# A change to a kernel

A Trainium2 kernel in raw Bass. Each change is traced through the code before it is run; then its result is given, and at the end why.

## The inputs

From the reference program:

~~~python
D_MODEL = 1024
BATCH = 1
SEQ = 512
DEPTH = 2
N_MEM = 256
N_MIXERS = 2
N_GLA = (DEPTH + 1) // 2
N_CONV = DEPTH // 2
GLA_HEADS = 4
GLA_DK = 128
GLA_DV = 256
GLA_QK = GLA_HEADS * GLA_DK
GLA_V = GLA_HEADS * GLA_DV
GLA_GATE_RANK = 16
GLA_GATE_NORM = 16.0
GLA_CHUNK = 64
CONV_CH = D_MODEL
CONV_WIDTH = 31
MEM_HEADS = 4
MEM_DH = 128
MEM_W = MEM_HEADS * MEM_DH
D_FF = 2816
ALPHA = (2 * DEPTH) ** 0.25
BETA = (8 * DEPTH) ** -0.25
LN_EPS = 1e-5
RMS_EPS = 1e-6
GLA_IN = 2 * GLA_QK + 2 * GLA_V + GLA_GATE_RANK + MEM_W
GLA_OUT_IN = GLA_V + MEM_W
CONV_IN = 2 * CONV_CH + MEM_W
CONV_OUT_IN = CONV_CH + MEM_W
kernel_name = "hybrid_gla_conformer_deepnorm_memory"
_drawn_inputs = setup_inputs
def setup_inputs(seed: int = 0) -> dict:
    key = jax.random.key(seed)
    ks = jax.random.split(key, 20)
    nrm = lambda k, shape, s: jax.random.normal(k, shape, jnp.float32) * s
    return {
        "x": nrm(ks[0], (BATCH, SEQ, D_MODEL), 1.0),
        "mem": nrm(ks[1], (BATCH, N_MEM, D_MODEL), 1.0),
        "ln_g": 1.0 + nrm(ks[2], (DEPTH, 3, D_MODEL), 0.01),
        "ln_b": nrm(ks[3], (DEPTH, 3, D_MODEL), 0.01),
        "ffn1_w_gu": nrm(ks[4], (DEPTH, D_MODEL, 2 * D_FF), D_MODEL ** -0.5),
        "ffn1_w_down": nrm(ks[5], (DEPTH, D_FF, D_MODEL), BETA * D_FF ** -0.5),
        "ffn2_w_gu": nrm(ks[6], (DEPTH, D_MODEL, 2 * D_FF), D_MODEL ** -0.5),
        "ffn2_w_down": nrm(ks[7], (DEPTH, D_FF, D_MODEL), BETA * D_FF ** -0.5),
        "mem_w_kv": nrm(ks[8], (DEPTH, D_MODEL, 2 * MEM_W), D_MODEL ** -0.5),
        "gla_w_in": nrm(ks[9], (N_GLA, D_MODEL, GLA_IN), D_MODEL ** -0.5),
        "gla_w_gate2": nrm(ks[10], (N_GLA, GLA_GATE_RANK, GLA_QK), GLA_GATE_RANK ** -0.5),
        "gla_b_gate": nrm(ks[11], (N_GLA, GLA_QK), 0.01),
        "gla_g_onorm": 1.0 + nrm(ks[12], (N_GLA, GLA_DV), 0.01),
        "gla_w_out": nrm(ks[13], (N_GLA, GLA_OUT_IN, D_MODEL), BETA * GLA_OUT_IN ** -0.5),
        "conv_w_in": nrm(ks[14], (N_CONV, D_MODEL, CONV_IN), D_MODEL ** -0.5),
        "conv_w_dw": nrm(ks[15], (N_CONV, CONV_WIDTH, CONV_CH), CONV_WIDTH ** -0.5),
        "conv_b_dw": nrm(ks[16], (N_CONV, CONV_CH), 0.01),
        "conv_ln_g": 1.0 + nrm(ks[17], (N_CONV, CONV_CH), 0.01),
        "conv_ln_b": nrm(ks[18], (N_CONV, CONV_CH), 0.01),
        "conv_w_out": nrm(ks[19], (N_CONV, CONV_OUT_IN, D_MODEL), BETA * CONV_OUT_IN ** -0.5),
    }
def setup_inputs(seed=0):
    import zlib
    import numpy as np
    out = dict(_drawn_inputs(seed))
    spreads = {}
    factors = {'gla_w_gate2': 3.108,
     'gla_b_gate': 24.252,
     'gla_g_onorm': 55.629,
     'conv_b_dw': 8.0,
     'conv_ln_g': 53.668,
     'conv_ln_b': 54.165,
     'mem': 3.328,
     'mem_w_kv': 3.24}
    for name, (base, spread) in spreads.items():
        noise = np.random.default_rng([zlib.crc32(name.encode()), seed]).standard_normal(out[name].shape)
        drawn = base * np.exp(spread * noise) if base else spread * noise
        out[name] = __import__('jax').numpy.asarray(drawn.astype(out[name].dtype))
    for name, factor in factors.items():
        out[name] = (out[name] * factor).astype(out[name].dtype)
    return out
~~~

## The kernel

This version passes the check below. Parts that the changes do not touch are left out, as marked.

~~~python
from contextlib import ExitStack
import concourse.bass as bass
from concourse import mybir
ALU = mybir.AluOpType
ACT = mybir.ActivationFunctionType
F32 = mybir.dt.float32
F32R = mybir.dt.float32r
I32 = mybir.dt.int32
AX_X = mybir.AxisListType.X
P = 128
SEQ = 512
D = 1024
DK = D // P
# ... lines 14 to 41 left out
FFN_N = [8, 70, 108, 168]
GLA_N, GLA_OUT_N = 46, 62
CONV_N, CONV_OUT_N = 146, 160
DIAG_N = CONV_N + 10
# ... lines 46 to 50 left out
LN_FFN = [0, 2, 3, 6]
LN_GLA_OUT, LN_CONV, LN_CONV_OUT = 1, 4, 5
# ... lines 53 to 56 left out
def build(nc, a, out):
    kv_dram = nc.dram_tensor("kv_scratch", (DEPTH, P, 2048), F32, kind="Internal").ap()
    with ExitStack() as ctx:
# ... lines 60 to 69 left out
        xhi = sb("xhi", [P, DK, SEQ], F32R)
# ... lines 71 to 73 left out
        whi = sb("whi", [P, 2, 8, 256], F32R)
# ... lines 75 to 102 left out
        _, states, att0 = views(
            ("q_k", [P, 8, SEQ], F32), ("states", [P, 2, 7, 256], F32), ("att0", [P, TB, P], F32))
        _, r_act, _, y_lo, y_hi = views(
            ("q_k2", [P, 8, SEQ], F32), ("r_act", [P, 8, SEQ], F32), ("mo_qm", [P, 12, SEQ], F32),
            ("y_lo", [P, 8, SEQ], F32R), ("y_hi", [P, 8, SEQ], F32R))
        conv_in, qm_c, mo_hi_c, mo_lo_c, kv_c, pp_c, c_lo, cin_hi, cin_lo = views(
            ("conv_in", [P, DK, PAD + SEQ], F32), ("qm_c", [P, HEADS, SEQ], F32),
            ("mo_hi_c", [P, HEADS, SEQ], F32R), ("mo_lo_c", [P, HEADS, SEQ], F32R),
            ("kv_c", [P, 2048], F32), ("pp_c", [P, 2048], F32), ("c_lo", [P, DK, SEQ], F32R),
            ("cin_hi", [P, 2, PAD + SEQ], F32R), ("cin_lo", [P, 2, PAD + SEQ], F32R))
        c_hi, = views(("c_hi", [P, DK, SEQ], F32R))
# ... lines 114 to 124 left out
        bank = [ctx.enter_context(nc.psum_tensor(f"bank{i}", [P, SEQ], F32)) for i in range(8)]
# ... lines 126 to 128 left out
        hi_ready, lo_ready, w_used = sem("hi_ready"), sem("lo_ready"), sem("w_used")
# ... lines 130 to 135 left out
        y_even, y_evac, res_done, u0_ready, u_acc, q_acc, sq_done = (
            sem(n) for n in ("y_even", "y_evac", "res_done", "u0_ready", "u_acc", "q_acc", "sq_done"))
# ... lines 138 to 140 left out
        centred, normed, affine_done, x_hi_ready, x_ready = (
            sem(n) for n in ("centred", "normed", "affine_done", "x_hi_ready", "x_ready"))
# ... lines 143 to 152 left out
        rms_mm, rms_var, rms_rs, rms_diag, rms_bcast, y_scaled, y_ready, y_hi_done, y_done, gla_masks = (
            sem(n) for n in ("rms_mm", "rms_var", "rms_rs", "rms_diag", "rms_bcast", "y_scaled",
                             "y_ready", "y_hi_done", "y_done", "gla_masks"))
# ... lines 156 to 161 left out
        def _(sp):
            def load(n, s, src, free=None):
                if not isinstance(n, int) or n >= 2:
                    sp.wait_ge(lo_ready, n - 1 if free is None else free)
# ... lines 166 to 168 left out
            def ffn(f):
# ... lines 170 to 172 left out
                n0 = FFN_N[f]
# ... lines 174 to 214 left out
            n = GLA_N
# ... lines 216 to 219 left out
            sp.wait_ge(x_ready, 8 * (LN_FFN[0] + 2))
# ... lines 221 to 225 left out
            out_proj(a["gla_w_out"][0], GLA_OUT_N)
# ... lines 227 to 229 left out
            n = CONV_N
# ... lines 231 to 235 left out
            sp.wait_ge(x_ready, 8 * (LN_FFN[2] + 2))
# ... lines 237 to 241 left out
            out_proj(a["conv_w_out"][0], CONV_OUT_N, free=DIAG_N)
# ... lines 243 to 250 left out
        def _(pool):
            def split_lo(n, s, kc=8, width=256, after_dve=False):
                pool.wait_ge(hi_ready, n + 1)
                if after_dve:
                    pool.wait_ge(lo_ready, n)
                nc.gpsimd.tensor_tensor(wlo[:, s, 0:kc, 0:width], raw[:, s, 0:kc, 0:width],
                                        whi[:, s, 0:kc, 0:width].bitcast(F32), ALU.subtract).then_inc(lo_ready, 1)
            def lo_of_x(ln, lo, hi):
                if ln >= 0 and ln != LN_CONV:
                    rsqrt(ln)
                for k in range(DK):
# ... lines 262 to 264 left out
                    nc.gpsimd.tensor_tensor(lo[:, k, :], u[:, k, :], hi[:, k, 0:SEQ].bitcast(F32),
                                            ALU.subtract).then_inc(x_ready, 1)
# ... lines 267 to 269 left out
            def ffn(f):
                n0 = FFN_N[f]
# ... lines 272 to 288 left out
            nc.gpsimd.affine_select(out=ident[:, :], in_=ident[:, :], compare_op=ALU.not_equal, fill=1.0,
                                    base=0, pattern=[[-1, P]], channel_multiplier=1).then_inc(consts, 1)
# ... lines 291 to 295 left out
            lo_of_x(-1, xlo, xhi)
# ... lines 297 to 300 left out
            split_lo(GLA_N, 0, 8, P)
            lo_of_x(LN_FFN[0], xlo, xhi)
# ... lines 303 to 305 left out
            nc.gpsimd.affine_select(out=m, in_=m, compare_op=ALU.is_ge, fill=0.0, base=0,
# ... lines 307 to 309 left out
            split_lo(GLA_N + 2, 0, after_dve=True)
            split_lo(GLA_N + 3, 1, 8, P)
            with pool.Fori(0, 5) as i:
                split_lo(GLA_N + 4 + 2 * i, 0)
                split_lo(GLA_N + 5 + 2 * i, 1)
            split_lo(GLA_N + 14, 0)
            pool.wait_ge(rms_var, 1)
            nc.gpsimd.tensor_tensor(rms_r, rms_v, minus_half, ALU.pow).then_inc(rms_rs, 1)
            split_lo(GLA_N + 15, 1)
            with pool.Fori(0, 2) as q:
                for c in range(4):
                    split_lo(GLA_OUT_N + 4 * q + c, c % 2, (A_K, A_K, B_K, B_K)[c])
            split_lo(FFN_N[1], 0)
            lo_of_x(LN_GLA_OUT, xlo, xhi)
            ffn(1)
            split_lo(FFN_N[2], 0)
            lo_of_x(LN_FFN[1], xlo, xhi)
            ffn(2)
            split_lo(CONV_N, 0)
            lo_of_x(LN_FFN[2], xlo, xhi)
# ... lines 330 to 335 left out
            n0 = CONV_N
# ... lines 337 to 351 left out
            def diag_lo(g):
# ... lines 353 to 360 left out
                last.then_inc(lo_ready, 1)
# ... lines 362 to 366 left out
            for c in range(3):
                split_lo(CONV_OUT_N + c, c % 2, (A_K, A_K, B_K)[c])
            rsqrt(LN_CONV)
            split_lo(CONV_OUT_N + 3, 1, B_K)
            lo_of_x(LN_CONV, c_lo, c_hi)
            for c in range(4):
                split_lo(CONV_OUT_N + 4 + c, c % 2, (A_K, A_K, B_K, B_K)[c])
            split_lo(FFN_N[3], 0)
            lo_of_x(LN_CONV_OUT, xlo, xhi)
            ffn(3)
            rsqrt(LN_FFN[3])
        @block.scalar
        def _(act):
            def split_hi(turn, s, kc=8, width=256, late=False):
# ... lines 381 to 383 left out
                if not isinstance(n, int) or n >= 2:
                    act.wait_ge(w_used, n - 1)
# ... lines 386 to 389 left out
                nc.scalar.copy(whi[:, s, 0:kc, 0:width], raw[:, s, 0:kc, 0:width]).then_inc(hi_ready, 1)
            def ffn_pair(f, i, nxt):
                t0 = FFN_N[f] // 2
                act.wait_ge(w_used, FFN_N[f] + 2 * i + 1)
# ... lines 394 to 398 left out
                act.wait_ge(w_used, FFN_N[f] + 2 * i + 2)
# ... lines 400 to 418 left out
            def down_pair(f, p, last=False):
                t0 = (FFN_N[f] + FK) // 2 + 2 * p
# ... lines 421 to 424 left out
                if isinstance(p, int) and p == 0:
                    shift_copy(LN_FFN[f])
                squares(LN_FFN[f], p)
                split_hi(t0 + 2, 1, 8 if last else DOWN_K[1], P if last and f == 0 else 256, late=f == 3)
            def out_proj(ln, n0):
                for q in range(2):
# ... lines 431 to 433 left out
                    if ln == LN_GLA_OUT or q:
# ... lines 435 to 462 left out
            def norm(ln, hi=xhi):
                affine(ln, hi, ROW_G + LN_ROW[ln] * DK, ROW_B + LN_ROW[ln] * DK)
            def ffn(f):
# ... lines 466 to 473 left out
                if f < 3:
                    norm(LN_FFN[f])
# ... lines 476 to 496 left out
            def x_part(k0):
                for k in range(k0, k0 + 4):
# ... lines 499 to 501 left out
                    nc.scalar.copy(xhi[:, k, :], u[:, k, :]).then_inc(x_hi_ready, 1)
# ... lines 503 to 509 left out
            for n in range(8):
                act.wait_ge(w_used, n + 1)
# ... lines 512 to 535 left out
            t0, n0 = GLA_N // 2, GLA_N
            act.dma_start(w_gate2, a["gla_w_gate2"][0]).then_inc(gate_w_loaded, 16)
            def step(j, kc=8, width=256):
                act.wait_ge(w_used, GLA_N + j + 1)
# ... lines 540 to 607 left out
            for j in range(4):
# ... lines 609 to 611 left out
                for k in (range(0, 4) if j == 2 else range(4, 8) if j == 3 else ()):
                    if k == 6:
                        split_hi(GLA_OUT_N // 2 + 1, 0, B_K)
                    act.wait_ge(y_ready, k + 1)
                    nc.scalar.copy(y_hi[:, k, :], u[:, k, :]).then_inc(y_hi_done, 1)
            out_proj(LN_GLA_OUT, GLA_OUT_N)
            ffn(1)
            ffn(2)
            t0 = CONV_N // 2
            def conv_step(j, kc=8):
                act.wait_ge(w_used, CONV_N + j + 1)
                split_hi(t0 + (j + 2) // 2, j % 2, kc)
            def diag_hi(g):
                act.wait_ge(w_used, DIAG_N + g - 1)
                for j in range(TAPS_K[g]):
                    for t in range(2):
                        w = w_tap_hi[:, t * WIDTH + 8 * g + j:t * WIDTH + 8 * g + j + 1].bitcast(F32)
                        last = nc.scalar.activation(whi[:, g % 2, j, t * P:(t + 1) * P], ident[:, :], ACT.Copy, scale=w)
# ... lines 630 to 651 left out
            shift_copy(LN_CONV)
# ... lines 653 to 662 left out
            act.wait_ge(w_used, DIAG_N)
# ... lines 664 to 667 left out
            squares(LN_CONV, 0)
            diag_hi(2)
            probs_back(1, 2)
            squares(LN_CONV, 1)
# ... lines 672 to 674 left out
            split_hi(CONV_OUT_N // 2, 0, A_K)
            probs_back(1, 3)
            split_hi(CONV_OUT_N // 2, 1, A_K)
# ... lines 678 to 682 left out
            squares(LN_CONV, 2)
            split_hi(CONV_OUT_N // 2 + 1, 0, B_K)
            squares(LN_CONV, 3)
            split_hi(CONV_OUT_N // 2 + 1, 1, B_K)
            affine(LN_CONV, c_hi, ROW_CG, ROW_CB, ACT.Silu)
            out_proj(LN_CONV_OUT, CONV_OUT_N)
            ffn(3)
            ln = LN_FFN[3]
# ... lines 691 to 704 left out
        def _(dve):
            def split_lo(n, s, kc=8, width=256):
                dve.wait_ge(hi_ready, n + 1)
                if n:
                    dve.wait_ge(lo_ready, n)
                nc.vector.tensor_tensor(wlo[:, s, 0:kc, 0:width], raw[:, s, 0:kc, 0:width],
                                        whi[:, s, 0:kc, 0:width].bitcast(F32), ALU.subtract).then_inc(lo_ready, 1)
            def ffn_pair(f, i):
                for t in range(2):
                    dve.wait_ge(w_used, FFN_N[f] + 2 * i + 2)
# ... lines 715 to 742 left out
            def residual_pair(ln, p, n_used, coef, b0=0, last=False):
                for t in range(2):
# ... lines 745 to 756 left out
                    if RES_PER[ln] == 2:
                        nc.vector.scalar_tensor_tensor(out=blk(u, d), in0=blk(xhi[:, :, :].bitcast(F32), d), scalar=ALPHA,
                                                       in1=blk(u, d), op0=ALU.mult, op1=ALU.add).then_inc(res_done, 1)
                        dve.wait_ge(res_done, res + 2)
                    if t == 0:
                        dve.wait_ge(y_even, EVEN_BASE[ln] + p + 1)
                    else:
                        dve.wait_ge(w_used, n_used)
# ... lines 765 to 782 left out
            def diagonals(to, values, done):
                for b in range(TB):
                    last = diagonal(to, values, b)
                last.then_inc(done, 1)
# ... lines 787 to 814 left out
            def ffn(f):
# ... lines 816 to 818 left out
                residual_ffn(LN_FFN[f], FFN_N[f] + FK)
                norm(LN_FFN[f])
# ... lines 821 to 852 left out
            split_lo(GLA_N + 1, 1, 8, P)
            dve.wait_ge(x_ready, 8 * (LN_FFN[0] + 2))
# ... lines 855 to 935 left out
            for h in range(HEADS):
# ... lines 937 to 945 left out
                for k in (2 * h, 2 * h + 1):
                    dve.wait_ge(y_hi_done, k + 1)
                    nc.vector.tensor_tensor(y_lo[:, k, :], u[:, k, :], y_hi[:, k, :].bitcast(F32),
                                            ALU.subtract).then_inc(y_done, 1)
            residual_out(LN_GLA_OUT, GLA_OUT_N)
            norm(LN_GLA_OUT)
            split_lo(FFN_N[1] + 1, 1)
            ffn(1)
            split_lo(FFN_N[2] + 1, 1)
            ffn(2)
            split_lo(CONV_N + 1, 1)
# ... lines 957 to 959 left out
                    for t in range(2):
                        c = 2 * i + t
                        src = conv_in[:, c, j:j + SEQ]
                        w = w_dw[:, c * WIDTH + j:c * WIDTH + j + 1]
                        if j == 0:
                            nc.vector.tensor_scalar(u[:, c, :], src, w, prm[:, ROW_BDW + c:ROW_BDW + c + 1],
                                                    ALU.mult, ALU.add).then_inc(taps_done, 1)
                        else:
                            dve.wait_ge(taps_done, 2 * WIDTH * i + 2 * (j - 1) + t + 1)
                            nc.vector.scalar_tensor_tensor(out=u[:, c, :], in0=src, scalar=w, in1=u[:, c, :],
                                                           op0=ALU.mult, op1=ALU.add).then_inc(taps_done, 1)
                    for step, *which in between.get(j, ()):
                        step(*which)
            def take_out_shift(i):
                for t in range(2):
                    d = 2 * i + t
                    if d == 0:
                        take_shift(LN_CONV)
                        continue
                    nc.vector.tensor_tensor(u[:, d, :], u[:, d, :], shift, ALU.subtract).then_inc(y_evac, 1)
                    if d < DK - 1:
                        add_sum(LN_CONV, d)
            def add_squares(i):
                if i:
                    add_square(LN_CONV, 2 * i, 0)
                if i < 3:
                    add_square(LN_CONV, 2 * i + 1, 1)
            dve.wait_ge(x_ready, 8 * (LN_FFN[2] + 2))
            dve.wait_ge(conv_pad, 1)
            taps(0, {27: [(maxima, 1, 0)], 30: [(normalise, 1, 0)]})
            dve.wait_ge(taps_done, 2 * WIDTH)
            dve.sem_inc(y_evac, 1)
            taps(1, {3: [(probs_back, 1, 0)], 14: [(mo_lo_part, 1, 0), (maxima, 1, 1)], 17: [(normalise, 1, 1)],
                     23: [(probs_back, 1, 1)]})
            dve.wait_ge(taps_done, 4 * WIDTH)
            mo_lo_part(1, 1)
            maxima(1, 2)
            take_out_shift(0)
            take_out_shift(1)
            normalise(1, 2)
            taps(2, {4: [(probs_back, 1, 2), (add_squares, 0)], 10: [(add_squares, 1), (mo_lo_part, 1, 2), (maxima, 1, 3)],
                     13: [(normalise, 1, 3)], 20: [(probs_back, 1, 3)], 23: [(mo_lo_part, 1, 3)]})
            dve.wait_ge(taps_done, 6 * WIDTH)
            take_out_shift(2)
            dve.wait_ge(conv_evac, 22)
            take_out_shift(3)
            add_squares(2)
            add_squares(3)
            norm(LN_CONV)
            dve.wait_ge(x_ready, 8 * (LN_CONV + 2))
            residual_out(LN_CONV_OUT, CONV_OUT_N)
            norm(LN_CONV_OUT)
            split_lo(FFN_N[3] + 1, 1)
            ffn(3)
        @block.tensor
        def _(pe):
            def mm3(to, s, k, t, hi, lo, start, stop):
                w = slice(t * P, t * P + P)
                nc.tensor.matmul(to, whi[:, s, k, w], hi, start=start, stop=False)
                nc.tensor.matmul(to, whi[:, s, k, w], lo, start=False, stop=False)
                return nc.tensor.matmul(to, wlo[:, s, k, w], hi, start=False, stop=stop)
            def chunk(n, s, banks, ready=None):
                pe.wait_ge(lo_ready, n + 1)
                if ready is not None:
                    last = by_halves(s, banks, xhi, xlo, ready, True)
                else:
                    for k in range(DK):
                        for t, b in enumerate(banks):
                            last = mm3(bank[b][:, :], s, k, t, xhi[:, k, :], xlo[:, k, :], k == 0, k == DK - 1)
                last.then_inc(w_used, 1)
            def by_halves(s, banks, hi, lo, ready, start):
                for k in range(DK + 1):
                    if k < DK:
                        pe.wait_ge(x_hi_ready, ready + k + 1)
                        for t, b in enumerate(banks):
                            for half in (whi, wlo):
                                nc.tensor.matmul(bank[b][:, :], half[:, s, k, t * P:t * P + P], hi[:, k, 0:SEQ],
                                                 start=(start and k == 0 and half is whi), stop=False)
                    if k:
                        pe.wait_ge(x_ready, ready + k)
# ... lines 1040 to 1045 stand in the diff
                if not isinstance(i, int):
                    pe.wait_ge(silu_done, FK * f + 2 * i)
                chunk(n, 0, (0, 1), 8 * (LN_FFN[f] if f else 0) if isinstance(i, int) else None)
                if not isinstance(i, int):
                    pe.wait_ge(mul_done, FK * f + 2 * i)
                chunk(n + 1, 1, (2, 3))
            def down_pair(f, p):
                ln, n = LN_FFN[f], FFN_N[f] + FK + 4 * p
                first = isinstance(p, int)
                k0 = 0
                for c, kc in enumerate(DOWN_K):
                    pe.wait_ge(lo_ready, n + c + 1)
                    if first and p == 0:
                        pe.wait_ge(h_done, FK * f + k0 + kc)
                        if c == 0:
                            pe.wait_ge(silu_done, FK * (f + 1))
                    for t in range(2):
                        if c == 0 and not (first and p == 0):
                            pe.wait_ge(y_evac, 8 * ln + 2 * p - 1 + t)
                        for k in range(k0, k0 + kc):
                            if first and p == 3 and t == 1 and k == FK - 1:
                                sums_u(ln)
                            last = mm3(bank[t][:, :], c % 2, k - k0, t, h_hi[:, k, :], h_lo[:, k, :], k == 0, k == FK - 1)
                        if t == 1:
                            last.then_inc(w_used, 1)
                        elif c == len(DOWN_K) - 1:
                            last.then_inc(y_even, 1)
                    k0 += kc
            def shift_sum(ln):
                pe.wait_ge(y_evac, 8 * ln + 1)
                nc.tensor.matmul(bank[4][:, :], ones[:, :], u[:, 0, :], start=True, stop=True).then_inc(shift_mm, 1)
            def column_sums(c0, x, start, stop):
                for b in range(TB):
# ... lines 1079 to 1100 stand in the diff
                    ffn_pair(f, i)
                down_pair(f, 0)
                shift_sum(LN_FFN[f])
# ... lines 1104 to 1110 stand in the diff
                pe.wait_ge(mo_done, HEADS * (m + 1))
                if p >= 2:
                    pe.wait_ge(y_evac, 8 * ln + 2 * (p - 2) + 2)
                for t in range(2):
# ... lines 1115 to 1127 stand in the diff
                    last.then_inc(w_used if t else y_even, 1)
            def scores(m, h):
                g = HEADS * m + h
                kt = kv_of[m][:, 0:1024].rearrange("p (h m) -> p h m", h=HEADS)
                pe.wait_ge(kv_loaded, 16 * (m + 1))
                if g:
                    pe.wait_ge(p_exp, 4 * g)
                for b in range(TB):
                    last = nc.tensor.matmul(bank[4 + b // 2][:, (b % 2) * 256:(b % 2) * 256 + 256],
                                            qm_of[m][:, h, b * P:(b + 1) * P], kt[:, h, :], start=True, stop=True)
                    if b % 2:
                        last.then_inc(scores_mm, 1)
            def transposes(m, h):
                g = HEADS * m + h
                probs = pp_of[m][:, 0:1024].rearrange("p (b m) -> p b m", b=TB)
                pe.wait_ge(p_norm, 4 * g + 4)
                if g:
                    pe.wait_ge(pt_evac, 2 * g)
                    pe.wait_ge(mo_done, g)
                for j in range(MB):
                    for b in range(TB):
                        last = nc.tensor.transpose(bank[6 + j][:, b * P:(b + 1) * P],
                                                   probs[:, b, j * P:(j + 1) * P], ident[:, :])
                    last.then_inc(pt_mm, 1)
            def outputs(m, h):
                g = HEADS * m + h
                v = kv_of[m][:, 1024:2048].rearrange("p (b e) -> p b e", b=MB)
                probs_t = pp_of[m][:, 1024:2048].rearrange("p (b s) -> p b s", b=MB)
                pe.wait_ge(pt_evac, 2 * g + 2)
                for j in range(MB):
                    last = nc.tensor.matmul(bank[7][:, :], v[:, j, h * P:(h + 1) * P], probs_t[:, j, :],
                                            start=(j == 0), stop=(j == MB - 1))
                last.then_inc(mo_mm, 1)
            pe.wait_ge(consts, 3)
            pe.wait_ge(mem_loaded, 16)
            for k in range(DK):
                if k >= 4:
                    pe.wait_ge(mem_hi_ready, 2 * (k - 4) + 1)
                for b in range(MB):
                    last = nc.tensor.transpose(bank[4 + k % 4][:, b * P:(b + 1) * P], mem_in[:, b, k * P:(k + 1) * P], ident[:, :])
                last.then_inc(tr_done, 1)
            def x_part(k0):
                pe.wait_ge(x_loaded, 16)
                for k in range(k0, k0 + 4):
                    if k < 4:
                        pe.wait_ge(mem_hi_ready, 2 * (k + 4) + 1)
                    else:
                        pe.wait_ge(tr_evac, k - 3)
                    for b in range(TB):
                        last = nc.tensor.transpose(bank[4 + k % 4][:, b * P:(b + 1) * P], xin[:, b, k * P:(k + 1) * P], ident[:, :])
                    last.then_inc(tr_done, 1)
            def parameters():
                pe.wait_ge(rows_loaded, 16 * 8)
                pe.wait_ge(tr_evac, 5)
                nc.tensor.transpose(bank[4][:, 0:ROWS], rows_in[:, :], ident[0:ROWS, 0:ROWS]).then_inc(tr_done, 1)
                pe.wait_ge(tr_evac, 6)
                for k in range(DK):
                    last = nc.tensor.transpose(bank[5][:, k * WIDTH:(k + 1) * WIDTH], dw_in[:, k * P:(k + 1) * P],
                                               ident[0:WIDTH, 0:WIDTH])
                last.then_inc(tr_done, 1)
            for n in range(8):
                pe.wait_ge(lo_ready, n + 1)
                if n >= 2:
                    pe.wait_ge(kv_evac, 2 * (n - 1))
                for k in range(DK):
                    if n == 0:
                        pe.wait_ge(mem_ready, k + 1)
                    for t in range(2):
                        last = mm3(bank[2 * (n % 2) + t][:, 0:NMEM], n % 2, k, t, mem_hi[:, k, :], mem_lo[:, k, :], k == 0, k == DK - 1)
                last.then_inc(w_used, 1)
                if n < 2:
                    x_part(4 * n)
                if n == 2:
                    parameters()
            pe.wait_ge(kv_evac, 16)
            pe.wait_ge(tr_evac, 10)
            for layer in range(DEPTH):
                for j in range(MB):
                    for h in range(HEADS):
                        last = nc.tensor.transpose(bank[4 + 2 * layer + j][:, h * P:(h + 1) * P],
# ... lines 1208 to 1210 left out
            n0 = GLA_N
# ... lines 1212 to 1216 left out
            chunk(n0, 0, (0,), 8 * (LN_FFN[0] + 1))
# ... lines 1218 to 1247 left out
            qkv_chunk(7)
            transposes(0, 3)
            pe.wait_ge(p_exp, 16)
            for e in range(8):
                pe.wait_ge(gla_evac, 5 + 8 + e + 1)
                if e == 2:
                    outputs(0, 3)
                if e == 3:
                    pe.wait_ge(mo_done, 4)
                if e >= 4:
                    pe.wait_ge(v_evac, e - 3)
                for b in range(TB):
                    last = nc.tensor.transpose(bank[4 + e % 4][:, b * P:(b + 1) * P], qkv[:, 8 + e, b * P:(b + 1) * P], ident[:, :])
                last.then_inc(vt_mm, 1)
            def keys_and_att(h):
                pe.wait_ge(prods, 4 * h + 4)
                if h:
                    pe.wait_ge(kdt_evac, h)
                for b in range(TB):
                    last = nc.tensor.transpose(bank[4][:, b * P:(b + 1) * P], qkv[:, 4 + h, b * P:(b + 1) * P], ident[:, :])
                last.then_inc(kdt_mm, 1)
                if h:
                    pe.wait_ge(att_evac, h)
                for b in range(TB):
                    tok = slice(b * P, (b + 1) * P)
                    last = nc.tensor.matmul(bank[5][:, tok], ke[:, h, tok], qkv[:, h, tok], start=True, stop=True)
                last.then_inc(att_mm, 1)
            def state_sums(h, chunks):
                if h or chunks[0]:
                    pe.wait_ge(state_done, 7 * h + chunks[0])
                for c in chunks:
                    rows = slice(64 * (c % 2), 64 * (c % 2) + 64)
                    last = nc.tensor.matmul(bank[6 + c % 2][:, (c // 2 % 2) * 256:(c // 2 % 2) * 256 + 256],
                                            bk[rows, h, (c // 2) * P:(c // 2 + 1) * P],
                                            v_tok[rows, c // 2, h * 256:(h + 1) * 256], start=True, stop=True)
                last.then_inc(ds_mm, 1)
            pe.wait_ge(v_evac, 8)
            keys_and_att(0)
            for h in range(HEADS):
                pe.wait_ge(kdt_evac, h + 1)
                state_sums(h, range(4))
                if h + 1 < HEADS:
                    keys_and_att(h + 1)
                state_sums(h, range(4, 7))
                pe.wait_ge(att_evac, h + 1)
                for e in range(2):
                    to = bank[2 * (h % 2) + e]
                    if h >= 2:
                        pe.wait_ge(o_read, 4 * (h - 2) + 2 * e + 2)
                    cols = slice(h * 256 + e * P, h * 256 + (e + 1) * P)
                    for b in range(TB):
                        nc.tensor.matmul(to[:, b * P:(b + 1) * P], v_tok[:, b, cols], att[h % 2][:, b, :],
                                         start=(b == 0), stop=False, skip_group_check=True)
                    for c in range(1, NCH):
                        if e == 0:
                            pe.wait_ge(state_done, 7 * h + c)
                        tok = slice(c * CHUNK, (c + 1) * CHUNK)
                        last = nc.tensor.matmul(to[:, tok], states[:, h % 2, c - 1, e * P:(e + 1) * P], qkv[:, h, tok],
                                                start=False, stop=(c == NCH - 1), skip_group_check=True)
                    last.then_inc(o_mm, 1)
            for j in range(4):
                if j < 2:
                    pe.wait_ge(o_read, (12, 16)[j])
                else:
                    pe.wait_ge(gla_evac, 21 + 2 * (j - 1))
                chunk(n0 + 12 + j, j % 2, (2 * (j % 2), 2 * (j % 2) + 1))
                if j == 0:
                    for h in range(HEADS):
                        pe.wait_ge(ss_done, h + 1)
                        for b in range(TB):
                            last = nc.tensor.matmul(bank[4][:, TB * h + b:TB * h + b + 1], ke[:, h, b * P:(b + 1) * P],
                                                    ones[:, 0:1], start=True, stop=True)
                    last.then_inc(rms_mm, 1)
                if j == 1:
                    for h in range(HEADS):
                        pe.wait_ge(rms_diag, h + 1)
                        nc.tensor.matmul(bank[4 + h][:, :], ones[:, :], ke[:, h, :], start=True, stop=True).then_inc(rms_bcast, 1)
            for q in range(2):
                for p in (2 * q, 2 * q + 1):
                    if q == 0:
# ... lines 1328 to 1337 stand in the diff
            def diag_chunk(g):
                pe.wait_ge(lo_ready, DIAG_N + g + 1)
                if g == 0:
                    pe.wait_ge(cin_done, 2)
                    pe.wait_ge(conv_evac, 20)
                for j in range(TAPS_K[g]):
                    tap = 8 * g + j
                    for t in range(2):
                        last = mm3(bank[2 + t][:, :], g % 2, j, t, cin_hi[:, t, tap:tap + SEQ], cin_lo[:, t, tap:tap + SEQ],
                                   tap == 0, tap == WIDTH - 1)
                last.then_inc(w_used, 1)
            def conv_chunk(j, read=None):
                if read is not None:
                    pe.wait_ge(conv_evac, read)
                chunk(n0 + j, j % 2, (2 * (j % 2), 2 * (j % 2) + 1), 8 * (LN_FFN[2] + 1) if j == 0 else None)
            for j in range(6):
                conv_chunk(j, 2 * (j - 1) if j >= 2 else None)
            pe.wait_ge(conv_evac, 9)
            scores(1, 0)
            pe.wait_ge(conv_evac, 10)
            conv_chunk(6)
            transposes(1, 0)
            pe.wait_ge(p_exp, 20)
            shift_sum(LN_CONV)
            pe.wait_ge(conv_evac, 12)
            conv_chunk(7)
            outputs(1, 0)
            pe.wait_ge(shift_ready, LN_CONV + 1)
            scores(1, 1)
            conv_chunk(8, 14)
            transposes(1, 1)
            conv_chunk(9, 16)
            outputs(1, 1)
            scores(1, 2)
            diag_chunk(0)
            transposes(1, 2)
            diag_chunk(1)
            outputs(1, 2)
            scores(1, 3)
            diag_chunk(2)
            transposes(1, 3)
            diag_chunk(3)
            outputs(1, 3)
            out_a(LN_CONV_OUT, CONV_OUT_N, 0, 1, mo_hi_c, mo_lo_c)
# ... lines 1382 to 1397 stand in the diff
                if k >= 4:
                    pe.wait_ge(fin_evac, k - 3)
                for b in range(TB):
                    last = nc.tensor.transpose(bank[k % 4][:, b * P:(b + 1) * P], u[:, k, b * P:(b + 1) * P], ident[:, :])
                last.then_inc(fin_mm, 1)
_INS = ["x", "mem", "ln_g", "ln_b", "ffn1_w_gu", "ffn1_w_down", "ffn2_w_gu", "ffn2_w_down", "mem_w_kv",
        "gla_w_in", "gla_w_gate2", "gla_b_gate", "gla_g_onorm", "gla_w_out",
        "conv_w_in", "conv_w_dw", "conv_b_dw", "conv_ln_g", "conv_ln_b", "conv_w_out"]
def kernel(**inputs):
    import numpy as _np
    import concourse.bacc as _bacc
    from concourse import mybir as _mybir
    from concourse.bass_utils import run_bass_kernel_spmd as _run
    nc = _bacc.Bacc("TRN2", target_bir_lowering=False, num_devices=1)
    arrays, aps = {}, {}
    for name in _INS:
        x = _np.ascontiguousarray(inputs[name])
        arrays[f"in_{name}_dram"] = x
        aps[name] = nc.dram_tensor(f"in_{name}_dram", x.shape, _mybir.dt.from_np(x.dtype), kind="ExternalInput").ap()
    out = nc.dram_tensor("out_0_dram", (1, SEQ, D), _mybir.dt.float32, kind="ExternalOutput").ap()
    build(nc, aps, out)
    r = _run(nc, [arrays], core_ids=[0])
    return r.results[0]["out_0_dram"]
~~~

## The check

Each version is built for the chip and then run in the instruction-level simulator with its race detector on. The run must end, and the outputs must be finite and agree with the reference within bounds. A version can fail by a data race, a semaphore race, a deadlock, NaN or inf, wrong values, a read of memory that it has not written, or a refusal by the build. The simulator fills memory that was never written with NaN and refuses most reads of bytes that still belong to an earlier tile. The race detector takes semaphore waits and drains, with what follows from them, as order. Queue order serves between TensorE's matmuls and transposes, except in the row-tile case below; on another engine it does not order a compute instruction's write after an earlier compute instruction's read, whatever the distance. It also counts as data races, when nothing orders them, two engines on one PSUM bank and 32-partition quadrant, reads included; two matmuls from different row tiles of one tiling mode into one bank and quadrant; and two Pool instructions in which different Q7 cores both read or both write the same 16 partitions, the cores being counted from each operand's start partition. A wait on an engine's compute instruction covers its earlier compute instructions. Most reads of SBUF or PSUM bytes last written under another tensor's name are refused, padding included.

## Change 1, to the kernel above

~~~diff
--- before.py
+++ after.py
@@ -1040,6 +1040,8 @@
                         for t, b in enumerate(banks):
                             last = nc.tensor.matmul(bank[b][:, :], whi[:, s, k - 1, t * P:t * P + P], lo[:, k - 1, :],
                                                     start=False, stop=(k == DK))
+                            if k == DK and t == 0 and not start:
+                                last.then_inc(y_even, 1)
                 return last
             def ffn_pair(f, i):
                 n = FFN_N[f] + 2 * i
@@ -1079,22 +1081,30 @@
                     last = nc.tensor.matmul(bank[5][:, c0 + b:c0 + b + 1], x[:, b * P:(b + 1) * P], ones[:, 0:1],
                                             start=(start and b == 0), stop=(stop and b == TB - 1), skip_group_check=True)
                 return last
+            NB = [2, 2, 5, 6]
+            def keep_busy(count, w=xhi[:, 0, 0:P], x=xhi[:, 0, :]):
+                for _ in range(count):
+                    nc.tensor.matmul(bank[4][:, :], w, x, start=True, stop=True)
             def sums_u(ln):
                 pe.wait_ge(u_acc, 6 * ln + 6)
                 column_sums(0, usum, True, False)
-            def stats(ln):
+            def stats(ln, n):
                 pe.wait_ge(q_acc, 6 * ln + 6)
                 column_sums(TB, qsum, False, False)
+                keep_busy(NB[0])
                 pe.wait_ge(y_evac, 8 * ln + 8)
                 column_sums(0, u[:, DK - 1, :], False, False)
+                keep_busy(NB[1])
                 pe.wait_ge(sq_done, 8 * ln + 8)
                 column_sums(TB, sq[1], False, True).then_inc(stats_mm, 1)
-                for _ in range(6):
-                    nc.tensor.matmul(bank[4][:, :], xhi[:, 0, 0:P], xhi[:, 0, :], start=True, stop=True)
+                keep_busy(NB[2])
                 pe.wait_ge(mean_diag, ln + 1)
                 nc.tensor.matmul(bank[6][:, :], ones[:, :], diag_mean, start=True, stop=True).then_inc(bcast_mm, 1)
                 pe.wait_ge(rstd_diag, ln + 1)
                 nc.tensor.matmul(bank[7][:, :], ones[:, :], diag_rstd, start=True, stop=True).then_inc(bcast_mm, 1)
+                if n is not None:
+                    pe.wait_ge(lo_ready, n + 1)
+                    keep_busy(NB[3], whi[:, 0, 0, 0:P], whi[:, 0, 0:2, :])
             def ffn(f):
                 ffn_pair(f, 0)
                 with pe.Fori(1, FK // 2) as i:
@@ -1104,7 +1114,7 @@
                 with pe.Fori(1, 3) as p:
                     down_pair(f, p)
                 down_pair(f, 3)
-                stats(LN_FFN[f])
+                stats(LN_FFN[f], (GLA_N, FFN_N[2], CONV_N, None)[f])
             def out_a(ln, n0, p, m, mo_hi, mo_lo):
                 n, b0 = n0 + 4 * (p // 2) + p % 2, 2 * (p % 2)
                 pe.wait_ge(lo_ready, n + 1)
@@ -1115,13 +1125,16 @@
                     for k in range(A_K):
                         last = mm3(bank[b0 + t][:, :], p % 2, k, t, mo_hi[:, k, :], mo_lo[:, k, :], k == 0, False)
                 last.then_inc(w_used, 1)
-            def out_b(ln, n0, p, y_h, y_l, done, base):
+            def out_b(ln, n0, p, y_h, y_l, base):
                 n, b0 = n0 + 4 * (p // 2) + 2 + p % 2, 2 * (p % 2)
                 pe.wait_ge(lo_ready, n + 1)
+                if p == 0 and base is not None:
+                    by_halves(0, (0, 1), y_h, y_l, base, False).then_inc(w_used, 1)
+                    return
                 for t in range(2):
                     for k in range(B_K):
                         if p == 0 and t == 0:
-                            pe.wait_ge(done, base + k + 1)
+                            pe.wait_ge(y_done, k + 1)
                         if p == 3 and t == 1 and k == B_K - 1:
                             sums_u(ln)
                         last = mm3(bank[b0 + t][:, :], p % 2, k, t, y_h[:, k, :], y_l[:, k, :], False, k == B_K - 1)
@@ -1328,10 +1341,10 @@
                         pe.wait_ge(gla_evac, 27 + 2 * p)
                     out_a(LN_GLA_OUT, GLA_OUT_N, p, 0, mo_hi_g, mo_lo_g)
                 for p in (2 * q, 2 * q + 1):
-                    out_b(LN_GLA_OUT, GLA_OUT_N, p, y_hi, y_lo, y_done, 0)
+                    out_b(LN_GLA_OUT, GLA_OUT_N, p, y_hi, y_lo, None)
                     if p == 0:
                         shift_sum(LN_GLA_OUT)
-            stats(LN_GLA_OUT)
+            stats(LN_GLA_OUT, FFN_N[1])
             ffn(1)
             ffn(2)
             n0 = CONV_N
@@ -1382,16 +1395,16 @@
             pe.wait_ge(conv_evac, 22)
             out_a(LN_CONV_OUT, CONV_OUT_N, 1, 1, mo_hi_c, mo_lo_c)
             sums_u(LN_CONV)
-            stats(LN_CONV)
+            stats(LN_CONV, CONV_OUT_N + 2)
             for q in range(2):
                 if q:
                     for p in (2, 3):
                         out_a(LN_CONV_OUT, CONV_OUT_N, p, 1, mo_hi_c, mo_lo_c)
                 for p in (2 * q, 2 * q + 1):
-                    out_b(LN_CONV_OUT, CONV_OUT_N, p, c_hi, c_lo, x_ready, 8 * (LN_CONV + 1))
+                    out_b(LN_CONV_OUT, CONV_OUT_N, p, c_hi, c_lo, 8 * (LN_CONV + 1))
                     if p == 0:
                         shift_sum(LN_CONV_OUT)
-            stats(LN_CONV_OUT)
+            stats(LN_CONV_OUT, FFN_N[3])
             ffn(3)
             for k in range(DK):
                 pe.wait_ge(affine_done, 8 * LN_FFN[3] + k + 1)
~~~

### Trace

1. Hunks in order.
 - `by_halves`: the t == 0 lo matmul at k == DK gets `then_inc(y_even, 1)` when `start` is false.
 - New `NB` and `keep_busy`: dummy matmuls into bank 4 from `xhi`, or from `whi`. `stats(ln, n)` places 2, 2 and 5 of them between its steps, and 6 more after a wait on `lo_ready >= n + 1`.
 - `ffn` passes n = (46, 108, 146, None).
 - `out_b` drops `done`. With p == 0 and a base it calls `by_halves(0, (0, 1), ...)`; otherwise p == 0 waits on `y_done`.
 - The GLA call passes None and `stats(.., 70)`. `stats(LN_CONV, 162)`, the conv `out_b` with base 40, and `stats(LN_CONV_OUT, 168)` follow.

2. `by_halves` in the conv `out_b`, p = 0. n = 160 + 0 + 2 + 0 = 162, slot 0, banks 0 and 1, as before.
 - k = 0: wait `x_hi_ready >= 41`; for t = 0 and 1, whi·c_hi[0] and wlo·c_hi[0] go to banks 0 and 1.
 - k = 1: wait `x_hi_ready >= 42`, hi parts of 1; wait `x_ready >= 41`, lo part of 0.
 - k = 4: wait 45, hi parts of 4; `x_ready >= 44`, lo part of 3.
 - k = 8: only `x_ready >= 48`; lo part of 7 with `stop` true. t = 0 increments `y_even`, t = 1 is returned and increments `w_used`.
 The three products for each k are the same as in `mm3`. No start flag is set, because `start and k == 0` is false.

3. Are the banks' earlier partial sums kept? `out_a` p = 0 opened banks 0 and 1 with `k == 0` as start and left stop False. Between it and `out_b`, PE writes banks 2, 3 (`out_a` p = 1), 5, 4, 6 and 7. The Trainium skill's PSUM page says that a first matmul clears only the bank holding its output, so the bits of banks 0 and 1 stay set and the new matmuls add. No bits are lost.

4. Does `x_hi_ready` reach 41 to 48 for the conv norm? The `affine` body is left out. The count can be formed: `x_part` gives 8, and the ffn(3) chunk waits with ready 8 * 6 = 48 up to `x_hi_ready >= 56`. That is 8 for the input plus 8 for each of norms 0 to 5, so norm 4 must contribute values 41 to 48 in the passing code. `affine(LN_CONV, c_hi, ...)` is the same helper that `norm` uses with `xhi`, and `by_halves` already relies on its increments for xhi. Norm 4's increments thus stand for c_hi[k].

5. Does B_K equal DK? `by_halves` runs 8 rows. The projection has 1024 + 512 input rows, 12 blocks; `mo_hi_c` has HEADS = 4, so the remaining B part is 8. `c_hi` and `c_lo` are [P, DK, SEQ], so `hi[:, k, 0:SEQ]` and `lo[:, k - 1, :]` are in bounds.

6. Is `y_even` still incremented once per pair? The early `return` skips the old increment, and the new one replaces it. `chunk` calls with start True, so it does not increment. When `y_even` fires, bank 0 is finished; the only later matmul of the pair writes bank 1, so DVE's read of bank 0 meets no PE write there. `w_used` covers bank 1. `shift_sum(LN_CONV_OUT)` stays in the caller and still waits for `y_evac >= 41`.

7. GLA `out_b`: formerly `pe.wait_ge(y_done, 0 + k + 1)`, now `pe.wait_ge(y_done, k + 1)`. Identical. For conv p = 1, 2, 3 that wait is not reached, as before; those instructions come after `x_ready >= 48` on the same queue.

8. Bank 4 earlier in `stats`. The dummies used to run after `y_evac` and `sq_done` reached 8 * ln + 8; NB[0] now runs after only `q_acc >= 6 * ln + 6`. Can another engine still read bank 4? `shift_sum` writes it and ACT's `shift_copy(ln)` takes it to `shift`; later blocks subtract `shift`, as in `nc.vector.tensor_tensor(u[:, d, :], u[:, d, :], shift, ALU.subtract)`. ACT runs `shift_copy` before `squares(..., 0)`, and `q_acc` counts sums of squares, so its sixth increment is behind those squares and the copy. A residual evacuation reading y from PSUM could not also take bank 4: the skill's PSUM page allows a VectorE instruction one PSUM tensor input. The hidden residual lines are not seen in full, but bank 4 has no late reader in printed code.

9. Bank 4 in the conv norm. `scores(1, 3)` wrote banks 4 and 5. `transposes(1, 3)` waits `p_norm >= 32`, which follows the exponentials and maxima that read them. `shift_copy(LN_CONV)` came before `scores(1, 1)` through `shift_ready`. Before the GLA output norm, the rms broadcast in bank 4 had already been replaced by `shift_sum(LN_GLA_OUT)`. Bank 4 is free in each.

10. Do interleaved dummies spoil bank 5? `column_sums` goes on with start False. The dummies' start True clears bank 4 only. The stats survive, and the same is true of the 6 dummies before the next norm.

11. Reads of `xhi`. All NB[0..2] matmuls precede both `bcast_mm` increments on PE. The affine uses the broadcast results, so its overwrite of `xhi` waits on a later PE instruction, which covers these reads. `xhi` is a tensor of its own, written since `x_part`.

12. Can the new `lo_ready >= n + 1` hang? Pool order answers it: `split_lo(GLA_N, 0, 8, P)`, `split_lo(FFN_N[1], 0)`, `split_lo(FFN_N[2], 0)`, `split_lo(CONV_N, 0)` and `split_lo(FFN_N[3], 0)` each stand before the matching `lo_of_x`, which begins with `rsqrt(ln)`. PE has just passed `rstd_diag`, which needs that rsqrt. For LN_CONV, the loop `for c in range(3)` does chunks 160 to 162, giving 163, before `rsqrt(LN_CONV)`. Its hi part needs `w_used >= 161`, from `out_a` p = 0, already issued. No cycle.

13. Reads of `whi[:, 0, 0:2, :]`. n = 46, 70, 108, 146, 162, 168 are all even, slot 0. The next overwrite of slot 0 is chunk n + 2's `split_hi`, waiting `w_used >= n + 1`, incremented by chunk n after the dummies. The hi write is ordered through `lo_ready`, since Pool waited `hi_ready >= n + 1`. Is all of it written? For n = 46 only 128 columns are fresh; columns 128 to 255 hold the earlier 256-wide down chunk of slot 0 under the same name, last used before. Stale but written, and the result is unused.

14. Legality: stationary [P, 128], moving 2 x 256 = 512 elements in one contiguous run, output 512 fp32, one bank, both operands F32R. The moving operand is 3-D against a 2-D output; sizes match. The Trainium skill does not say a shape rule against it.

15. Semaphore races: new waits are on `lo_ready`, whose value n + 1 `chunk`/`out_b` wait on anyway, and on `x_hi_ready`, incremented by ACT. `y_even` still comes only from PE.

16. Weighing: no fault is found. The riskiest new accesses are the early bank 4 writes, closed by `pe.wait_ge(q_acc, 6 * ln + 6)`, and the c_hi reads, closed by `pe.wait_ge(x_hi_ready, ready + k + 1)`. Residual doubt lies in the hidden affine and residual lines and the 3-D operand. The forecast is a pass.

Verdict before the run: it passes the check (chance of passing: 86 in 100).

### Result

The version passed the check.

## Why change 1 passed

A near version failed with a data race:

~~~text
RaceCondition: Single-core race (core 0)
WRITE(xhi) without proper synchronization with prior op READ(xhi) which is PE instruction #2075, but this WRITE is only synchronized with PE instructions through #2069.
Prior Instruction I-5803 :  PE Matmult out=[dt.float32@bank4_set:[[512, 128], [1, 512]]] in=[dt.float32r@xhi_set:[[4096, 128], [1, 512]], dt.float32r@xhi_set:[[4096, 128], [1, 128]]] start_tensor_calc=True stop_tensor_calc=True tile_size=(128, 128) tile_position=(0, 0) 
[cut]
~~~

From that version to this one:

~~~diff
--- before.py
+++ after.py
@@ -1083,11 +1083,11 @@
                 return last
             NB = [2, 2, 5, 6]
-            def keep_busy(count):
+            def keep_busy(count, w=xhi[:, 0, 0:P], x=xhi[:, 0, :]):
                 for _ in range(count):
-                    nc.tensor.matmul(bank[4][:, :], xhi[:, 0, 0:P], xhi[:, 0, :], start=True, stop=True)
+                    nc.tensor.matmul(bank[4][:, :], w, x, start=True, stop=True)
             def sums_u(ln):
                 pe.wait_ge(u_acc, 6 * ln + 6)
                 column_sums(0, usum, True, False)
-            def stats(ln):
+            def stats(ln, n):
                 pe.wait_ge(q_acc, 6 * ln + 6)
                 column_sums(TB, qsum, False, False)
@@ -1103,5 +1103,7 @@
                 pe.wait_ge(rstd_diag, ln + 1)
                 nc.tensor.matmul(bank[7][:, :], ones[:, :], diag_rstd, start=True, stop=True).then_inc(bcast_mm, 1)
-                keep_busy(NB[3])
+                if n is not None:
+                    pe.wait_ge(lo_ready, n + 1)
+                    keep_busy(NB[3], whi[:, 0, 0, 0:P], whi[:, 0, 0:2, :])
             def ffn(f):
                 ffn_pair(f, 0)
@@ -1113,5 +1115,5 @@
                     down_pair(f, p)
                 down_pair(f, 3)
-                stats(LN_FFN[f])
+                stats(LN_FFN[f], (GLA_N, FFN_N[2], CONV_N, None)[f])
             def out_a(ln, n0, p, m, mo_hi, mo_lo):
                 n, b0 = n0 + 4 * (p // 2) + p % 2, 2 * (p % 2)
@@ -1343,5 +1345,5 @@
                     if p == 0:
                         shift_sum(LN_GLA_OUT)
-            stats(LN_GLA_OUT)
+            stats(LN_GLA_OUT, FFN_N[1])
             ffn(1)
             ffn(2)
@@ -1394,5 +1396,5 @@
             out_a(LN_CONV_OUT, CONV_OUT_N, 1, 1, mo_hi_c, mo_lo_c)
             sums_u(LN_CONV)
-            stats(LN_CONV)
+            stats(LN_CONV, CONV_OUT_N + 2)
             for q in range(2):
                 if q:
@@ -1403,5 +1405,5 @@
                     if p == 0:
                         shift_sum(LN_CONV_OUT)
-            stats(LN_CONV_OUT)
+            stats(LN_CONV_OUT, FFN_N[3])
             ffn(3)
             for k in range(DK):
~~~

The easiest place to break was the last group of dummy matmuls, placed after both `bcast_mm` increments. Those increments are the last PE events that the norm needs before its affine step rewrites `xhi`. A PE read of `xhi` issued after them is covered by no wait on the writer's side.

The near version did exactly that: `keep_busy(NB[3])` read `xhi[:, 0, 0:P]` and `xhi[:, 0, :]` into bank 4. The message says WRITE(xhi) is synchronized with PE only through #2069, while the read is #2075. That is six instructions later, which fits NB[3] = 6 with #2069 likely the `bcast_mm` matmul and #2075 the last dummy.

The passing version reads `whi[:, 0, 0, 0:P]` and `whi[:, 0, 0:2, :]` instead, behind `pe.wait_ge(lo_ready, n + 1)`. That wait follows `pool.wait_ge(hi_ready, n + 1)` in `split_lo`, so the writes to slot 0 come first. The next overwrite of the slot is behind `w_used` of chunk n, a later PE instruction. The deciding rule, from the check and the message, is that a wait on an engine's compute instruction covers its earlier compute instructions and not its later ones. The earlier dummies on `xhi` precede `bcast_mm` and are therefore covered.

On a chip. No chip run of this version is shown, and a pass in the simulator leaves that open.

The trace in hindsight. The forecast was right. Steps 11 and 13 decided it: `xhi` is read only before `bcast_mm`, and the later dummies read slot 0 of `whi` between `lo_ready` and `w_used`. Step 13's account that the other 128 columns at n = 46 are stale but written holds.

Step 12's count also holds: "For LN_CONV, the loop `for c in range(3)` does chunks 160 to 162, giving 163, before `rsqrt(LN_CONV)`" recounts correctly. 

Steps 4, 8 and 11 rested on the left-out affine, `shift_copy` and residual lines. The result settles the `x_hi_ready` count of 41 to 48 for `c_hi`, the early bank 4 writes after `q_acc`, and the 3-D moving operand, as far as build and simulator go.

To carry over. When filler matmuls are added after the last semaphore increment that a later writer waits for, check that their operands are not what that writer overwrites; operands held until an increment on a later PE compute instruction, with a wait for their own writer, are safe.
